# A change to a kernel

A Trainium2 kernel in Tile. Each change is traced through the code before it is run; then its result is given, and at the end why.

## The inputs

From the reference program:

~~~python
D_MODEL = 2048
BATCH = 1
SEQ = 256
DEPTH = 2
CHUNK = 64
Q_BLOCK = 128
N_MIXERS = 2
CONV_WIDTH = 31
N_HEADS = 16
QK_NOPE_DIM = 128
QK_ROPE_DIM = 64
V_HEAD_DIM = 128
Q_LORA_RANK = 512
KV_LORA_RANK = 512
D_FF = 4 * D_MODEL
ROPE_THETA = 10000.0
NORM_EPS = 1e-6
LN_EPS = 1e-5
N_CONV_LAYERS = (DEPTH + 1) // 2
N_MLA_LAYERS = DEPTH // 2
kernel_name = "hybrid_conformer_conv_mla_sqrelu_trunk"
_drawn_inputs = setup_inputs
def setup_inputs(seed: int = 0) -> dict:
    key = jax.random.key(seed)
    ks = iter(jax.random.split(key, 32))
    f32 = jnp.float32
    def dense(shape, fan_in):
        return jax.random.normal(next(ks), shape, f32) * (fan_in ** -0.5)
    def gain(shape):
        return 1.0 + 0.02 * jax.random.normal(next(ks), shape, f32)
    def bias(shape):
        return 0.02 * jax.random.normal(next(ks), shape, f32)
    Nc, Nm, D = N_CONV_LAYERS, N_MLA_LAYERS, D_MODEL
    x = jax.random.normal(next(ks), (BATCH, SEQ, D), f32)
    positions = jnp.broadcast_to(jnp.arange(SEQ, dtype=jnp.int32)[None, :], (BATCH, SEQ))
    return {
        "x": x,
        "positions": positions,
        "norm_mixer_g": gain((DEPTH, D)),
        "norm_mlp_g": gain((DEPTH, D)),
        "conv_w_pw1": dense((Nc, D, 2 * D), D),
        "conv_b_pw1": bias((Nc, 2 * D)),
        "conv_w_dw": dense((Nc, CONV_WIDTH, D), CONV_WIDTH),
        "conv_b_dw": bias((Nc, D)),
        "conv_ln_g": gain((Nc, D)),
        "conv_ln_b": bias((Nc, D)),
        "conv_w_pw2": dense((Nc, D, D), D),
        "conv_b_pw2": bias((Nc, D)),
        "mla_w_in": dense((Nm, D, Q_LORA_RANK + KV_LORA_RANK + QK_ROPE_DIM), D),
        "mla_q_norm_g": gain((Nm, Q_LORA_RANK)),
        "mla_kv_norm_g": gain((Nm, KV_LORA_RANK)),
        "mla_w_q_up": dense((Nm, Q_LORA_RANK, N_HEADS * (QK_NOPE_DIM + QK_ROPE_DIM)), Q_LORA_RANK),
        "mla_w_kv_up": dense((Nm, KV_LORA_RANK, N_HEADS * (QK_NOPE_DIM + V_HEAD_DIM)), KV_LORA_RANK),
        "mla_w_o": dense((Nm, N_HEADS * V_HEAD_DIM, D), N_HEADS * V_HEAD_DIM),
        "mlp_w1": dense((DEPTH, D, D_FF), D),
        "mlp_w2": dense((DEPTH, D_FF, D), D_FF),
        "final_norm_g": gain((D,)),
    }
def setup_inputs(seed=0):
    import zlib
    import numpy as np
    out = dict(_drawn_inputs(seed))
    spreads = {}
    factors = {'norm_mixer_g': 4.019,
     'conv_b_pw1': 4.105,
     'conv_ln_g': 3.94,
     'conv_ln_b': 4.626,
     'conv_b_pw2': 2.671,
     'mla_q_norm_g': 8.0,
     'mla_kv_norm_g': 8.0,
     'final_norm_g': 2.905}
    for name, (base, spread) in spreads.items():
        noise = np.random.default_rng([zlib.crc32(name.encode()), seed]).standard_normal(out[name].shape)
        drawn = base * np.exp(spread * noise) if base else spread * noise
        out[name] = __import__('jax').numpy.asarray(drawn.astype(out[name].dtype))
    for name, factor in factors.items():
        out[name] = (out[name] * factor).astype(out[name].dtype)
    return out
~~~

## The kernel

This version passes the check below. Parts that the changes do not touch are left out, as marked.

~~~python
import math
from contextlib import ExitStack
from fractions import Fraction
import concourse.bass as bass
import concourse.tile as tile
from concourse import mybir
from concourse._compat import with_exitstack
from concourse.masks import make_identity
F32 = mybir.dt.float32
F32R = mybir.dt.float32r
BF16 = mybir.dt.bfloat16
I32 = mybir.dt.int32
AF = mybir.ActivationFunctionType
ALU = mybir.AluOpType
AX = mybir.AxisListType
P = 128
D = 2048
KC = D // P
T = 2
S = T * P
FF = 4 * D
NB = 512
NNB = D // NB
W = 31
PAD = W - 1
H = 16
DN = 128
DR = 64
DV = 128
QR = 512
KR = 512
CHUNK = 64
HALVES = 2
PAD_CONST = 24
PAD_SMALL = 32
PAD_RIGHT = 48
PAD_KV = 8
PAD_O = 56
WB = 6
LOOK = WB // 2 - 1
LAST_PE = 22
SIDE = 2
LAST_SIDE = (3, 6, 4)
JOIN = 14
LEAD = 7
# ... lines 46 to 52 stand in the diff
LN_EPS = 1e-5
SCALE = (DN + DR) ** -0.5
NEG = -1.0e30
TWO_PI = 2.0 * math.pi
def two_pi_parts(n, bits=6):
    rest = Fraction("6.283185307179586476925286766559005768394338798750")
    parts, lsb = [], Fraction(1, 8)
    for _ in range(n):
        q = (rest // lsb) * lsb
        parts.append(float(q))
        rest -= q
        lsb /= 1 << bits
    return parts
PI_PARTS = two_pi_parts(9)
@with_exitstack
def trunk_kernel(
    ctx: ExitStack,
    tc: tile.TileContext,
    x: bass.AP,
    positions: bass.AP,
    norm_mixer_g: bass.AP,
    norm_mlp_g: bass.AP,
    conv_w_pw1: bass.AP,
    conv_b_pw1: bass.AP,
    conv_w_dw: bass.AP,
    conv_b_dw: bass.AP,
    conv_ln_g: bass.AP,
    conv_ln_b: bass.AP,
    conv_w_pw2: bass.AP,
    conv_b_pw2: bass.AP,
    mla_w_in: bass.AP,
    mla_q_norm_g: bass.AP,
    mla_kv_norm_g: bass.AP,
    mla_w_q_up: bass.AP,
    mla_w_kv_up: bass.AP,
    mla_w_o: bass.AP,
    mlp_w1: bass.AP,
    mlp_w2: bass.AP,
    final_norm_g: bass.AP,
    inv_freq: bass.AP,
    out: bass.AP,
):
    nc = tc.nc
    PSUM = bass.MemoryType.PSUM
    const = ctx.enter_context(tc.tile_pool(name="const", bufs=1))
    main = ctx.enter_context(tc.tile_pool(name="main", bufs=1))
    wpool = ctx.enter_context(tc.tile_pool(name="wpool", bufs=2))
    small = ctx.enter_context(tc.tile_pool(name="small", bufs=2))
    psum, psum_cx = {}, [ExitStack()]
    def repool(name, **banks):
        psum_cx[0].close()
        psum_cx[0] = ExitStack()
        psum.clear()
        for kind, n in banks.items():
            psum[kind] = psum_cx[0].enter_context(tc.tile_pool(name=kind + name, bufs=n, space=PSUM, reuse_waits="tile"))
    ctx.callback(lambda: psum_cx[0].close())
    const.tile([P, PAD_CONST], F32, name="pad_const")
    small.tile([P, PAD_SMALL], F32, tag="pad_small", name="pad_small", bufs=1)
    edge = ctx.enter_context(tc.tile_pool(name="edge", bufs=1, side="right"))
# ... lines 112 to 114 left out
    def nm(s):
        uid[0] += 1
        return f"{s}_{uid[0]}"
    def acc_tile():
        return psum["acc"].tile([P, NB], F32, tag="acc", name=nm("acc"))
    def tr_tile():
        return psum["tr"].tile([P, NB], F32, tag="tr", name=nm("tr")) if "tr" in psum else acc_tile()
    def load(srcs, nj):
        raw = wpool.tile([P, nj, sum(src.shape[-1] for src in srcs)], F32, tag="raw", name=nm("raw"), bufs=3)
        at = 0
        for src in srcs:
            nc.sync.dma_start(raw[:, :, at : at + src.shape[-1]], src)
            at += src.shape[-1]
        return raw
    def split_half(raw, h, eng):
        _, nj, cols = raw.shape
        js = slice(h * nj // 2, (h + 1) * nj // 2)
        hi = wpool.tile([P, nj // 2, cols], F32R, tag="hi", name=nm("hi"), bufs=WB)
        lo = wpool.tile([P, nj // 2, cols], F32R, tag="lo", name=nm("lo"), bufs=WB)
        nc.scalar.activation(hi, raw[:, js, :], AF.Copy)
        eng.tensor_tensor(lo, raw[:, js, :], hi.bitcast(F32), op=ALU.subtract)
        return hi, lo
    def split(raw, eng):
        half = raw.shape[1] // 2
        parts = [split_half(raw, h, eng) for h in range(2)]
        def at_j(j):
            hi, lo = parts[j // half]
            return hi[:, j % half, :], lo[:, j % half, :]
        return at_j
    def load_split(srcs, nj):
        return split(load(srcs, nj), nc.vector)
    def rows(w, k0, nk, c0, n):
        return w[k0 * P : (k0 + nk) * P, c0 : c0 + n].rearrange(
            "(j p) n -> p j n", p=P
        )
    def mm3(ps, sh, sl, mh, ml, start, stop):
        nc.tensor.matmul(ps, sh, mh, start=start, stop=False)
        nc.tensor.matmul(ps, sl, mh, start=False, stop=False)
        nc.tensor.matmul(ps, sh, ml, start=False, stop=stop)
    def hi_part(ps, hi, scale=1.0):
        nc.scalar.activation(hi, ps, AF.Copy, scale=scale)
    def lo_part(ps, hi, lo, scale=None):
        if scale is None:
            nc.vector.tensor_tensor(lo, ps, hi.bitcast(F32), op=ALU.subtract)
        else:
            nc.vector.scalar_tensor_tensor(
                out=lo, in0=ps, scalar=scale, in1=hi.bitcast(F32), op0=ALU.mult, op1=ALU.subtract
            )
    def rsqrt(ms, n, eps, name):
        v = small.tile([P, n], F32, tag=f"v{name}", name=nm("v"))
        y = small.tile([P, n], F32, tag=f"y{name}", name=nm("y"))
        t = small.tile([P, n], F32, tag=f"t{name}", name=nm("t"))
        nc.vector.tensor_scalar(v, ms, scalar1=eps, scalar2=None, op0=ALU.add)
        nc.scalar.activation(t, v, AF.Sqrt)
        nc.vector.reciprocal(y, t)
        nc.vector.scalar_tensor_tensor(out=t, in0=y, scalar=-0.5, in1=y, op0=ALU.mult, op1=ALU.mult)
        nc.vector.tensor_tensor(t, t, v, op=ALU.mult)
        nc.vector.scalar_tensor_tensor(out=y, in0=t, scalar=1.5, in1=y, op0=ALU.add, op1=ALU.mult)
        return y
    def warm(fn):
        w = small.tile([P, 1], F32, tag="warm", name=nm("warm"))
        nc.scalar.activation(w, ident[:, 0:1], fn)
    def keep_warm(src, n):
        pt = acc_tile()
        for i in range(n):
            nc.tensor.transpose(pt[:, i % 4 * P : (i % 4 + 1) * P], src, ident)
    def rms_rstd(ssq, n_parts, dim, name):
        ms = small.tile([P, T], F32, tag=f"ms{name}", name=nm("ms"))
        if n_parts > 1:
            nc.vector.tensor_reduce(ms, ssq, axis=AX.X, op=ALU.add)
            nc.vector.tensor_scalar(ms, ms, scalar1=1.0 / dim, scalar2=None, op0=ALU.mult)
        else:
            nc.vector.tensor_scalar(ms, ssq[:, :, 0], scalar1=1.0 / dim, scalar2=None, op0=ALU.mult)
        return rsqrt(ms, T, EPS, name)
    def to_T(src, k0, hi, lo, gain, pt=None):
        pt = pt if pt is not None else tr_tile()
        for j in range(2):
            for t in range(T):
                nc.tensor.transpose(
                    pt[:, j * S + t * P : j * S + (t + 1) * P],
                    src[:, t, (k0 + j) * P : (k0 + j + 1) * P],
                    ident,
                )
        ps = [pt[:, j * S : (j + 1) * S] for j in range(2)]
        for j in range(2):
            hi_part(ps[j], hi(k0 + j), gain[:, k0 + j : k0 + j + 1])
        for j in range(2):
            lo_part(ps[j], hi(k0 + j), lo(k0 + j), gain[:, k0 + j : k0 + j + 1])
    repool("c", acc=4, tr=1, sum=3)
    xs = main.tile([P, T, D], F32, name="xs")
    for h in range(2):
        for t in range(T):
            (nc.sync, nc.scalar)[t].dma_start(
                xs[:, t, h * (D // 2) : (h + 1) * (D // 2)],
                x[0, t * P : (t + 1) * P, h * (D // 2) : (h + 1) * (D // 2)],
# ... lines 210 to 214 left out
    def stage_rows(pool, srcs, queue):
        stage = pool.tile([P, P], F32, tag="stage", name=nm("stage"), bufs=6)
        at = 0
# ... lines 218 to 221 left out
    def turn(dst, stage):
        n = dst.shape[-1]
# ... lines 224 to 226 left out
    n_vecs, n_vecs2 = (sum(r for _, r in v) for v in (vec_rows, vec_rows2))
# ... lines 228 to 234 left out
    def right_pool(name, bufs):
        xt_cx[0].close()
        xt_cx[0] = ExitStack()
        return xt_cx[0].enter_context(tc.tile_pool(name=name, bufs=bufs, side="right", reuse_waits="tile"))
    ctx.callback(lambda: xt_cx[0].close())
    def open_xt(name):
        pool = right_pool(name, 1)
        xt[:] = [
            pool.tile([P, KC // NNB, 2 * S], F32R, name=nm("xt")) for _ in range(NNB)
        ]
    xhl = lambda k: xt[k // 4][:, k % 4, :]
    xh = lambda k: xhl(k)[:, :S]
    xl = lambda k: xhl(k)[:, S:]
    open_xt("xt0")
    scratch = main.tile([P, NB], F32, name="scratch")
    xh_kt = lambda k, t: xh(k)[:, t * P : (t + 1) * P]
    xl_kt = lambda k, t: xl(k)[:, t * P : (t + 1) * P]
    def residual_stage(last, gain, r_scale=None):
        ssq = small.tile([P, T, NNB], F32, tag="ssq", name=nm("ssq")) if last else None
        def add(n, ps, t):
            sl = slice(n * NB, (n + 1) * NB)
            if r_scale is None:
                nc.vector.tensor_tensor(xs[:, t, sl], ps[t], xs[:, t, sl], op=ALU.add)
            else:
                nc.vector.scalar_tensor_tensor(
                    out=xs[:, t, sl], in0=ps[t], scalar=r_scale[:, t : t + 1], in1=xs[:, t, sl],
                    op0=ALU.mult, op1=ALU.add,
                )
        def prepare(n, only=None):
            sl = slice(n * NB, (n + 1) * NB)
            if last:
                if gain is not None:
                    for j in range(2):
                        to_T(xs, 4 * n + 2 * j, xh, xl, gain)
                for t in range(T) if only is None else [only]:
                    nc.scalar.activation(scratch, xs[:, t, sl], AF.Square, accum_out=ssq[:, t, n : n + 1])
        return ssq, add, prepare
    def product_A(w, k_lo, nk, hi, lo, add, prepare, blocks=range(NNB), due=(), finish=None, before=None):
        due = list(due)
        for n in blocks:
            ps = [acc_tile() for _ in range(T)]
            n_end = 3 if finish is not None and n == blocks[-1] else 0
            wjs = []
            def products(u, t):
                for j in range(4):
                    k = 4 * u + j
                    mm3(ps[t], hi(k, t), lo(k, t), *wjs[u](j), k == 0, k == nk - 1)
            for u in range(nk // 4):
                wjs.append(load_split([rows(w, k_lo + 4 * u, 4, n * NB, NB)], 4))
                if u < nk // 4 - n_end:
                    for j in range(4):
                        k = 4 * u + j
                        for t in range(T):
                            mm3(ps[t], hi(k, t), lo(k, t), *wjs[u](j), k == 0, k == nk - 1)
                while due:
                    prepare(due.pop(0))
                if u == 0 and n_end:
                    before()
            if n_end:
                for t in range(T):
                    for u in range(nk // 4 - n_end, nk // 4):
                        products(u, t)
                    add(n, ps, t)
                    prepare(n, t)
                    finish(t)
            else:
                for t in range(T):
                    add(n, ps, t)
# ... lines 303 to 465 stand in the diff
        ln_g = vecs2[:, 0:KC]
        ln_b = vecs2[:, KC : 2 * KC]
        g_q = vecs2[:, 2 * KC : 2 * KC + QR // P]
        g_kv = vecs2[:, 2 * KC + QR // P :]
        NW = W * KC // 4
        w_dw = cv.tile([P, W * KC], F32, name="w_dw")
        vecs_rows = stage_rows(cv, vec_rows, nc.scalar)
        xn = cv.tile([P, T, D], F32, tag="tok", name="xn")
        b2 = cv.tile([P, D], F32, name="b2")
        cn = cv.tile([P, T, D], F32, tag="tok", name="cn")
        sh = cv.tile([P, KC, S], F32R, name="sh")
        sl_ = cv.tile([P, KC, S], F32R, name="sl_")
        stats = cv.tile([P, T, KC // 2, 6], F32, name="stats")
        UC = 2
        NU = UC * KC
        raws, wjs = {}, {}
        def conv_load(n):
            if n < NU:
                c, k = n // UC, n % UC * 8
                raws[n] = load(
                    [rows(conv_w_pw1[0], k, 8, c * P, P), rows(conv_w_pw1[0], k, 8, D + c * P, P)], 8
                )
            elif n < NU + KC // 2:
                raws[n] = load([rows(conv_w_pw2[0], 2 * (n - NU), 2, 0, 2 * NB)], 2)
        def conv_half(n, h):
            if n < NU + KC // 2:
                wjs[n, h] = split_half(raws[n], h, nc.gpsimd if 0 < n + h and (n, h) < (NU + 1, 1) else nc.vector)
        def conv_split(n):
            conv_half(n, 0)
            conv_half(n, 1)
        def conv_w(n, j):
            half = raws[n].shape[1] // 2
            hi, lo = wjs[n, j // half]
            return hi[:, j % half, :], lo[:, j % half, :]
        def conv_mm(c, k0, nk=4):
            for k in range(k0, k0 + nk):
                wh, wl = conv_w(UC * c + k // 8, k % 8)
                for b in range(2):
                    bs = slice(b * P, (b + 1) * P)
                    o = pss[c][b][:, :S]
                    nc.tensor.matmul(o, wh[:, bs], xh(k), start=k == 0, stop=False)
                    nc.tensor.matmul(o, wh[:, bs], xl(k), start=False, stop=False)
                    nc.tensor.matmul(o, wl[:, bs], xh(k), start=False, stop=k == KC - 1)
# ... lines 509 to 512 left out
        def sum_tile():
            return psum["sum"].tile([P, NB], F32, tag="sum", name=nm("sum"))
# ... lines 515 to 518 left out
        def glu(c):
            ub = ubs[c] = cv2.tile([P, PAD + S], F32, tag="ub", name=nm("ub"), bufs=3)
            (nc.vector if c == KC - 1 else nc.gpsimd).memset(ub[:, 0:PAD], 0.0)
            sg = cv2.tile([P, S], F32, tag="sg", name=nm("sg"), bufs=1)
            va, ga = pss.pop(c)
            nc.scalar.activation(sg, ga[:, :S], AF.Sigmoid, bias=b_pw1[:, KC + c : KC + c + 1])
            if c == KC - 1:
                nc.vector.scalar_tensor_tensor(
                    out=ub[:, PAD:], in0=va[:, :S], scalar=b_pw1[:, c : c + 1], in1=sg, op0=ALU.add, op1=ALU.mult
                )
            else:
                vb = cv2.tile([P, S], F32, tag="vb", name=nm("vb"), bufs=1)
                nc.scalar.activation(vb, va[:, :S], AF.Identity, bias=b_pw1[:, c : c + 1])
                nc.gpsimd.tensor_tensor(ub[:, PAD:], vb, sg, op=ALU.mult)
        def product(c, w):
            pr = cv2.tile([P, S], F32, tag="tp", name=nm("tp"), bufs=sum(LAST_SIDE))
            nc.scalar.activation(pr, ubs[c][:, w : w + S], AF.Copy, scale=tap(c, w))
            return pr
        def diag(c, w):
            dg = cv2.tile([P, P], F32, tag="dg", name=nm("dg"), bufs=LAST_PE)
            nc.scalar.activation(dg, ident, AF.Copy, scale=tap(c, w))
            return dg
        dgs, last_sum, turns = [], [], {}
        def last_products(w0, w1):
            for w in range(w0, w1):
# ... lines 544 to 546 left out
        def start_sum(c):
# ... lines 548 to 554 left out
            else:
                pcs[c] = acc_tile()[:, :S]
                o = sum_tile()[:, :S]
                last_sum.append(o)
# ... lines 559 to 562 left out
            left[c] = list(range(w + n, W))
            left[c].insert(min(JOIN, len(left[c]) - 1), None)
        def side_sum(c):
            ps = sides[c]
            step = 1
            while step < len(ps):
                for i in range(0, len(ps) - step, 2 * step):
                    nc.gpsimd.tensor_tensor(ps[i], ps[i], ps[i + step], op=ALU.add)
                step *= 2
        def dve_tap(c):
            w = left[c].pop(0)
            out = pcs[c]
            if w is None:
                nc.vector.tensor_tensor(out, out, sides[c][0], op=ALU.add)
                return
            if c == KC - 1 and w == LAST_PE + n_side(c):
                nc.vector.tensor_scalar(
                    out, ubs[c][:, w : w + S], scalar1=tap(c, w), scalar2=b_dw[:, c : c + 1],
                    op0=ALU.mult, op1=ALU.add,
                )
                return
            if not left[c]:
                if c == KC - 1:
                    half = cv2.tile([P, S], F32, tag="half", name=nm("half"), bufs=1)
                    nc.vector.scalar_tensor_tensor(
                        out=half, in0=ubs[c][:, w : w + S], scalar=tap(c, w), in1=out, op0=ALU.mult, op1=ALU.add
                    )
                    nc.vector.tensor_tensor(ca_part(c), last_sum[0], half, op=ALU.add)
                    return
                out = ca_part(c)
            nc.vector.scalar_tensor_tensor(
                out=out, in0=ubs[c][:, w : w + S], scalar=tap(c, w), in1=pcs[c], op0=ALU.mult, op1=ALU.add
            )
        def dve_taps(c, fill):
            n, last = 0, turns.get("last")
            lead = 0 if c in (0, KC - 1) else LEAD
            while sum(len(v) for v in left.values()) > rest(c):
# ... lines 600 to 613 left out
                last = turns["last"] = k
# ... lines 615 to 641 left out
        for i in range(4):
            w_rows.append(cv.tile([P, P], F32, tag="stage", name=nm("stage"), bufs=6))
# ... lines 644 to 648 left out
        with tc.manual_schedule():
# ... lines 650 to 654 left out
            for h in range(2):
                hs = slice(h * D // 2, (h + 1) * D // 2)
# ... lines 657 to 782 left out
            for m in range(NP):
# ... lines 784 to 787 left out
                for j in range(2):
                    k = 2 * m + j
                    wh, wl = conv_w(NU + m, j)
                    for b in range(2):
                        bs = slice(b * NB, (b + 1) * NB)
# ... lines 793 to 799 left out
                sl = slice(i * NB, (i + 1) * NB)
                nc.vector.tensor_tensor(xs[:, t, sl], xs[:, t, sl], b2[:, sl], op=ALU.add)
        ssq, add, prepare = residual_stage(True, g_mlp[0])
# ... lines 803 to 806 left out
    HR = DR // 2
    with tc.tile_pool(name="rt", bufs=1, reuse_waits="tile") as rt:
# ... lines 809 to 817 left out
        MAGIC = 1.5 * 2.0**23
# ... lines 819 to 822 left out
        def turns(dst, src, unit):
            nc.vector.tensor_scalar(
                dst, src, scalar1=1.0 / (TWO_PI * unit), scalar2=MAGIC, op0=ALU.mult, op1=ALU.add
# ... lines 826 to 857 left out
    ssq = mlp(0, ssq, g_mix[1])
    with ExitStack() as cx:
        at = cx.enter_context(tc.tile_pool(name="at", bufs=1, reuse_waits="tile"))
        at2 = cx.enter_context(tc.tile_pool(name="at2", bufs=2, reuse_waits="tile"))
        def rope(dst, src, t, nh, eng):
            a, b = src[:, :, 0:HR], src[:, :, HR:DR]
            cb = cos[:, t : t + 1, :].broadcast_to([P, nh, HR])
            sb = sin[:, t : t + 1, :].broadcast_to([P, nh, HR])
# ... lines 866 to 872 left out
        HG = 4
# ... lines 874 to 878 left out
        units, pieces = [], {}
        def unit(key, srcs, shape):
# ... lines 881 to 889 left out
        def q_units(g):
            hs = slice(g * HG, (g + 1) * HG)
# ... lines 892 to 906 left out
        raws, parts = {}, {}
        def u_load(n):
            if n < len(units):
                srcs, shape = units[n]
                raw = raws[n] = wpool.tile(shape, F32, tag="raw", name=nm("raw"), bufs=3)
# ... lines 912 to 919 left out
        def w_at(key, j):
            n = pieces[key]
            half = units[n][1][1] // 2
            hi, lo = parts[n, j // half]
# ... lines 924 to 974 left out
            return [gp[0].tile([P, HG, S], F32R, tag=tag + c, name=nm(tag + c)) for c in "hl"]
# ... lines 976 to 978 left out
        def kv_piece(g, i, c):
            key = ("kvu", g, i)
# ... lines 981 to 986 left out
            if c < 2:
                o = po[:, :S]
                ns = slice(c * (DN + DV), c * (DN + DV) + DN)
                for j in range(NJ):
                    wh, wl = w_at(key, j)
# ... lines 992 to 995 left out
            else:
# ... lines 997 to 999 left out
                for j in range(NJ):
                    wh, wl = (a.rearrange("p (h n) -> p h n", h=2)[:, :, DN:] for a in w_at(key, j))
                    mm3(o, kvh[:, j, ts], kvl[:, j, ts], wh, wl, j == 0, j == NJ - 1)
                nc.vector.tensor_copy(vvs[g][:, t, 2 * i * DV : 2 * (i + 1) * DV], po[:, : 2 * DV])
        def qn_piece(g, i):
            key = ("qn", g)
# ... lines 1006 to 1011 left out
            for j in range(NJ):
                wh, wl = w_at(key, j)
# ... lines 1014 to 1017 left out
        def qp_piece(g, t):
            key = ("qp", g)
# ... lines 1020 to 1022 left out
            for j in range(NJ):
                wh, wl = w_at(key, j)
# ... lines 1025 to 1029 left out
            hl = qps[g, t] = at2.tile([P, HG, 2, DR], F32R, tag="qhl", name=nm("qhl"))
# ... lines 1031 to 1043 left out
        def qp_turn(g, m):
# ... lines 1045 to 1054 left out
            hs = slice(2 * m, 2 * m + 2)
# ... lines 1056 to 1115 left out
        def o_piece(k):
# ... lines 1117 to 1120 left out
            wh, wl = w_at(("o", m), j)
            for b in range(2):
                bs = slice(b * NB, (b + 1) * NB)
                for t in range(T):
                    mm3(ps_o[b][t], oh_kt(k, t), ol_kt(k, t), wh[:, bs], wl[:, bs], k == 0, k == H - 1)
        with tc.manual_schedule():
# ... lines 1127 to 1133 left out
            ps = [[acc_tile() for _ in range(2)] for _ in range(T)]
            for k in range(KC):
# ... lines 1136 to 1140 left out
                wh, wl = w_at(("kv", u), j)
# ... lines 1142 to 1150 left out
            ps = [acc_tile() for _ in range(T)]
            for k in range(KC):
# ... lines 1153 to 1156 left out
                wh, wl = w_at(("q", u), j)
# ... lines 1158 to 1212 left out
            for g in range(NG):
                for i in range(HG):
                    h = g * HG + i
                    n = -(-len(work) // (HG - i))
                    todo, work = work[:n], work[n:]
# ... lines 1218 to 1245 left out
        ssq, add, prepare = residual_stage(True, g_mlp[1])
# ... lines 1247 to 1255 left out
    def gained(t, n):
        sl = slice(n * NB, (n + 1) * NB)
        nc.vector.tensor_tensor(xs[:, t, sl], xs[:, t, sl], fin["g"][:, sl], op=ALU.mult)
    def finish(ssq, t):
        v = small.tile([P, 1], F32, tag="msf", name=nm("ms"))
        w = small.tile([P, 1], F32, tag="wsf", name=nm("ws"))
        y = small.tile([P, 1], F32, tag="ysf", name=nm("ys"))
        q = small.tile([P, 1], F32, tag="qsf", name=nm("qs"))
        n = NNB - 1
        nc.vector.scalar_tensor_tensor(
            out=part[t], in0=ssq[:, t, n : n + 1], scalar=1.0 / D, in1=part[t], op0=ALU.mult, op1=ALU.add
        )
        n = NNB - 2
        nc.vector.tensor_scalar(v, ssq[:, t, n : n + 1], scalar1=1.0 / D, scalar2=part[t], op0=ALU.mult, op1=ALU.add)
        nc.scalar.activation(w, v, AF.Sqrt)
        nc.vector.reciprocal(y, w)
        nc.vector.scalar_tensor_tensor(out=q, in0=y, scalar=v, in1=y, op0=ALU.mult, op1=ALU.mult)
        nc.vector.tensor_scalar(q, q, scalar1=-0.5, scalar2=1.5, op0=ALU.mult, op1=ALU.add)
        nc.vector.tensor_tensor(y, y, q, op=ALU.mult)
        for n in range(NNB):
            ob = xs[:, t, n * NB : (n + 1) * NB]
            if n >= NNB // 2:
                nc.vector.scalar_tensor_tensor(
                    out=ob, in0=ob, scalar=y, in1=fin["g"][:, n * NB : (n + 1) * NB], op0=ALU.mult, op1=ALU.mult
                )
            else:
                nc.scalar.activation(ob, ob, AF.Copy, scale=y)
            nc.sync.dma_start(out[0, t * P : (t + 1) * P, n * NB : (n + 1) * NB], ob)
    part = []
    def before(ssq):
        for t in range(T):
            m = small.tile([P, 1], F32, tag="msp", name=nm("msp"))
            nc.vector.tensor_reduce(m, ssq[:, t, : NNB // 2], axis=AX.X, op=ALU.add)
            nc.vector.tensor_scalar(m, m, scalar1=1.0 / D, scalar2=EPS, op0=ALU.mult, op1=ALU.add)
            part.append(m)
            for n in range(NNB // 2):
                gained(t, n)
# ... lines 1293 to 1298 left out
def kernel(**inputs):
# ... lines 1300 to 1306 left out
    for name, a in given.items():
        arrays[f"in_{name}"] = a
        args.append(nc.dram_tensor(f"in_{name}", a.shape, mybir.dt.from_np(a.dtype), kind="ExternalInput").ap())
    args.append(nc.dram_tensor("out_0", (1, S, D), F32, kind="ExternalOutput").ap())
# ... lines 1311 to 1314 left out
~~~

## The check

Each version is built for the chip and then run in the instruction-level simulator with its race detector on. The run must end, and the outputs must be finite and agree with the reference within bounds. A version can fail by a data race, a semaphore race, a deadlock, NaN or inf, wrong values, a read of memory that it has not written, or a refusal by the build. The simulator fills memory that was never written with NaN and refuses most reads of bytes that still belong to an earlier tile. Tile gives a tile its slot at its first write; tiles of one tag take their slots in the order in which the code first writes them, while other ready work may be reordered; a deadlock over slots is found when the kernel is built.

## Change 1, to the kernel above

~~~diff
--- before.py
+++ after.py
@@ -46,7 +46,7 @@
 REST = (16, 18, 22)
 LAST_REST = (20, 17, 0)
 FILL_AT = (5, 15)
-SEVENS = (0, 2, 4, 6, 8, 10, 12)
+SEVENS = (1, 3, 5, 7, 9, 11, 12)
 N_WARM = 14
 N_WARM_LN = (8, 26, 14)
 EPS = 1e-6
@@ -303,163 +303,269 @@
                 due.append(n)
         while due:
             prepare(due.pop(0))
-    def split_part(src, eng):
-        _, nj, cols = src.shape
-        hi = wpool.tile([P, nj, cols], F32R, tag="hi", name=nm("hi"), bufs=WB)
-        lo = wpool.tile([P, nj, cols], F32R, tag="lo", name=nm("lo"), bufs=WB)
-        nc.scalar.activation(hi, src, AF.Copy)
-        eng.tensor_tensor(lo, src, hi.bitcast(F32), op=ALU.subtract)
-        return hi, lo
     NPAIR = FF // P // HALVES // 2
-    seven = lambda p: p in SEVENS
-    LAST_SEVEN = max(p for p in range(NPAIR) if seven(p))
+    LAST_SEVEN = max(SEVENS)
+    N_SEVEN = len(SEVENS)
     A11, A22, A12, S3, S1, S2, S4 = range(7)
-    def down(w, k_lo, hs, xs_add, prepare, pre, mp, finish=None, before=None):
-        for n2 in range(NNB // 2):
+    class Unit:
+        def __init__(self, src, nj, chunks):
+            self.src, self.nj, self.chunks = src, nj, chunks
+    class Chunk:
+        def __init__(self, prep, run, after=()):
+            self.prep, self.run, self.after = prep, run, after
+    def hi_lo(n):
+        return [wpool.tile([P, n, NB], F32R, tag=c, name=nm(c), bufs=WB) for c in ("hi", "lo")]
+    def split_into(parts, src):
+        nc.scalar.activation(parts[0], src, AF.Copy)
+        nc.vector.tensor_tensor(parts[1], src, parts[0].bitcast(F32), op=ALU.subtract)
+    def stream(units, todo):
+        raws, parts, late = {}, {}, []
+        def start(u):
+            if u < len(units):
+                raws[u] = load([units[u].src], units[u].nj)
+        chunks = [(u, c) for u, unit in enumerate(units) for c in range(len(unit.chunks))]
+        done = [0]
+        def prep():
+            n = done[0]
+            if n == len(chunks):
+                return
+            done[0] += 1
+            u, c = chunks[n]
+            held = late[:]
+            late.clear()
+            more = units[u].chunks[c].prep(raws[u], parts.setdefault(u, {}))
+            if more is not None:
+                late.append(more)
+            for fn in held:
+                fn()
+            if c == units[u].last_read:
+                start(u + 3)
+        for u in range(3):
+            start(u)
+        for n, (u, c) in enumerate(chunks):
+            while done[0] < min(n + WB, len(chunks)):
+                prep()
+                if todo:
+                    todo.pop(0)()
+            if done[0] == len(chunks):
+                while late:
+                    late.pop(0)()
+            chunk = units[u].chunks[c]
+            chunk.run(parts[u])
+            todo += chunk.after
+        while todo:
+            todo.pop(0)()
+    def mlp(layer, ssq, next_gain, finish=None, before=None, last_w1=None):
+        w1, w2 = mlp_w1[layer], mlp_w2[layer]
+        units, nkh = [], FF // P // HALVES
+        r2 = small.tile([P, T], F32, tag="r2", name=nm("r2"))
+        out_ssq, pre = [], []
+        def up_unit(hs, c0, u, ps, after):
+            def chunk(h):
+                def prep(raw, parts):
+                    parts[h] = hi_lo(2)
+                    split_into(parts[h], raw[:, 2 * h : 2 * h + 2, :])
+                def run(parts):
+                    if not ps:
+                        ps.extend(acc_tile() for _ in range(4))
+                    wh, wl = parts.pop(h)
+                    for j in range(2):
+                        k = 4 * u + 2 * h + j
+                        for b in range(4):
+                            bs = slice(b * P, (b + 1) * P)
+                            nc.tensor.matmul(ps[b], wh[:, j, bs], xhl(k), start=k == 0, stop=False)
+                            nc.tensor.matmul(ps[b][:, :S], wl[:, j, bs], xh(k), start=False, stop=k == KC - 1)
+                return Chunk(prep, run, after if h == 1 else [])
+            unit = Unit(rows(w1, 4 * u, 4, c0, NB), 4, [chunk(h) for h in range(2)])
+            unit.last_read = 1
+            return unit
+        def up_steps(mp, hs, p, ps, b2):
+            held = {}
+            def square():
+                v = mp.tile([P, 2, S], F32, tag="v", name=nm("v"), bufs=2)
+                for b in range(2):
+                    nc.scalar.activation(v[:, b, :], ps[2 * b2 + b][:, S:], AF.Copy)
+                for b in range(2):
+                    nc.vector.tensor_tensor(v[:, b, :], ps[2 * b2 + b][:, :S], v[:, b, :], op=ALU.add)
+                if p in SEVENS:
+                    f = mp.tile([P, 8, P], F32, tag="W", name=nm("W"), bufs=1)
+                    nc.vector.scalar_tensor_tensor(
+                        out=f[:, 0:4, :].rearrange("p (b t) n -> p b (t n)", b=2), in0=v, scalar=0.0, in1=v,
+                        op0=ALU.max, op1=ALU.mult,
+                    )
+                    nc.gpsimd.tensor_tensor(
+                        f[:, 4:6, :], f[:, 0:1, :].broadcast_to([P, 2, P]), f[:, 1:3, :], op=ALU.subtract
+                    )
+                    nc.gpsimd.tensor_tensor(f[:, 6, :], f[:, 1, :], f[:, 5, :], op=ALU.subtract)
+                    nc.gpsimd.tensor_tensor(f[:, 7, :], f[:, 3, :], f[:, 6, :], op=ALU.subtract)
+                    held["src"], shape, tag, n = f[:, 1:8, :], [P, 7, P], "s", N_SEVEN
+                else:
+                    nc.vector.scalar_tensor_tensor(out=v, in0=v, scalar=0.0, in1=v, op0=ALU.max, op1=ALU.mult)
+                    held["src"], shape, tag, n = v, [P, 2, S], "g", NPAIR - N_SEVEN
+                held["hl"] = [mp.tile(shape, F32R, tag=tag + c, name=nm(tag + c), bufs=n) for c in "hl"]
+            def part():
+                hs[p] = held["hl"]
+                split_into(hs[p], held["src"])
+            return square, part
+        def down_units(mp, hs, hf, n2):
+            last = hf == HALVES - 1
+            nssq, _, prepare = residual_stage(last, next_gain, r2)
+            if last:
+                if not out_ssq:
+                    out_ssq.append(nssq)
+                nssq = out_ssq[0]
             na, nb = 2 * n2, 2 * n2 + 1
             banks, seen = {}, set()
             outs = {(1, nb): "P2", (1, na): "Q3", (0, nb): "P4", (0, na): "Q0"}
+            tail = last and n2 == NNB // 2 - 1 and finish is not None
+            kept = []
+            def xs_add(n, src, t):
+                sl = slice(n * NB, (n + 1) * NB)
+                nc.vector.scalar_tensor_tensor(
+                    out=xs[:, t, sl], in0=src, scalar=r2[:, t : t + 1], in1=xs[:, t, sl], op0=ALU.mult, op1=ALU.add
+                )
             def mm(name, sh, sl, mh, ml, stop):
                 if name not in banks:
                     banks[name] = acc_tile()
                 mm3(banks[name], sh, sl, mh, ml, name not in seen, stop)
                 seen.add(name)
-            def plain(p, parts, n, t):
-                for k in range(2):
-                    wh, wl = parts[k]
-                    gh, gl = (a[:, k, t * P : (t + 1) * P] for a in hs[p])
-                    bs = slice((n - na) * NB, (n - na + 1) * NB)
-                    mm(outs[t, n], gh, gl, wh[:, 0, bs], wl[:, 0, bs], p == NPAIR - 1 and k == 1)
+            def plain(p, k, part, n, t):
+                gh, gl = (a[:, k, t * P : (t + 1) * P] for a in hs[p])
+                bs = n - na
+                mm(outs[t, n], gh, gl, part[0][:, bs, :], part[1][:, bs, :], p == NPAIR - 1 and k == 1)
             def early():
                 s1, s5 = (mp.tile([P, NB], F32, tag="v", name=nm("v"), bufs=2) for _ in range(2))
                 uv = mp.tile([P, 2, NB], F32, tag="W", name=nm("W"), bufs=1)
                 u, v = uv[:, 0, :], uv[:, 1, :]
-                nc.scalar.activation(s1, banks["P1"], AF.Copy)
-                nc.scalar.activation(s5, banks["Q5"], AF.Copy)
-                nc.vector.tensor_tensor(u, s1, banks["Q6"], op=ALU.subtract)
-                nc.vector.tensor_tensor(v, u, banks["Q7"], op=ALU.subtract)
-                xs_add(nb, s1, 1)
-                xs_add(nb, v, 0)
-                nc.gpsimd.tensor_tensor(u, s5, u, op=ALU.subtract)
-                nc.gpsimd.tensor_tensor(v, s5, v, op=ALU.subtract)
-                xs_add(na, u, 1)
-                xs_add(na, v, 0)
-            last = finish is not None and n2 == NNB // 2 - 1
-            kept = []
-            for p in range(NPAIR):
-                raw = load([rows(w, k_lo + 2 * p, 2, na * NB, 2 * NB)], 2)
-                if seven(p):
-                    x = raw.rearrange("p j (b n) -> p (j b) n", b=2)
-                    tt = mp.tile([P, 2, NB], F32, tag="T", name=nm("T"), bufs=1)
-                    nc.vector.tensor_tensor(tt, x[:, 0:1, :].broadcast_to([P, 2, NB]), x[:, 1:3, :], op=ALU.add)
-                    one = split_part(x[:, 1:2, :], nc.vector)
-                    t13 = split_part(tt, nc.vector)
-                    for i in range(2):
-                        nc.vector.tensor_tensor(tt[:, i, :], tt[:, 0, :], x[:, 2 + i, :], op=ALU.add)
-                    two = split_part(x[:, 2:4, :], nc.vector)
-                    t24 = split_part(tt, nc.vector)
-                    gh, gl = hs[p]
-                    for name, f, part, i in (
-                        ("P1", A11, one, 0), ("Q5", S1, t13, 0), ("Q7", S3, t13, 1), ("Q6", S2, t24, 0),
-                        ("P4", A22, t24, 1), ("P2", A12, two, 1), ("Q3", S4, two, 0),
-                    ):
-                        mm(name, gh[:, f, :], gl[:, f, :], part[0][:, i, :], part[1][:, i, :],
-                           p == LAST_SEVEN and name in ("P1", "Q5", "Q6", "Q7"))
-                    if p == LAST_SEVEN:
-                        early()
-                else:
-                    parts = [split_half(raw, h, nc.vector) for h in range(2)]
-                    if last and p > LAST_SEVEN:
-                        kept.append((p, parts))
-                    else:
-                        for t in range(T):
-                            for n in (na, nb):
-                                plain(p, parts, n, t)
-                    if p > LAST_SEVEN and pre:
-                        prepare(pre.pop(0))
-            if last:
-                before()
+                def first():
+                    nc.scalar.activation(s1, banks["P1"], AF.Copy)
+                    nc.scalar.activation(s5, banks["Q5"], AF.Copy)
+                    nc.vector.tensor_tensor(u, s1, banks["Q6"], op=ALU.subtract)
+                    nc.vector.tensor_tensor(v, u, banks["Q7"], op=ALU.subtract)
+                def second():
+                    xs_add(nb, s1, 1)
+                    xs_add(nb, v, 0)
+                    nc.gpsimd.tensor_tensor(u, s5, u, op=ALU.subtract)
+                    nc.gpsimd.tensor_tensor(v, s5, v, op=ALU.subtract)
+                def third():
+                    xs_add(na, u, 1)
+                    xs_add(na, v, 0)
+                return [first, second, third]
+            def end():
+                for t, n in ((0, nb), (1, nb), (1, na), (0, na)):
+                    xs_add(n, banks[outs[t, n]], t)
+                if last:
+                    pre.extend((prepare, n) for n in (na, nb))
+            def finale():
+                before(nssq)
                 for t in range(T):
                     for n in (nb, na):
                         for p, parts in kept:
-                            plain(p, parts, n, t)
+                            for k in range(2):
+                                plain(p, k, parts[k], n, t)
                         xs_add(n, banks[outs[t, n]], t)
                         prepare(n, t)
-                    finish(t)
-            else:
-                for t, n in ((0, nb), (1, nb), (1, na), (0, na)):
-                    xs_add(n, banks[outs[t, n]], t)
-                pre += [na, nb]
-        if finish is None:
-            while pre:
-                prepare(pre.pop(0))
-    def mlp(layer, ssq, next_gain, finish=None, before=None, last_w1=None):
+                    finish(nssq, t)
+            def next_prepare():
+                if pre:
+                    fn, n = pre.pop(0)
+                    fn(n)
+            def plain_unit(p):
+                def chunk(k):
+                    def prep(raw, parts):
+                        parts[k] = hi_lo(2)
+                        split_into(parts[k], raw[:, k, :].rearrange("p (b n) -> p b n", b=2))
+                    def run(parts):
+                        if tail and p > LAST_SEVEN:
+                            if k == 0:
+                                kept.append((p, parts))
+                            if p == NPAIR - 1 and k == 1:
+                                finale()
+                            return
+                        for t in range(T):
+                            for n in (na, nb):
+                                plain(p, k, parts[k], n, t)
+                    after = []
+                    if k == 1 and p > LAST_SEVEN + 1:
+                        after = [next_prepare]
+                    if k == 1 and p == NPAIR - 1 and not tail:
+                        after = after + [end]
+                    return Chunk(prep, run, after)
+                return [chunk(k) for k in range(2)], 1
+            def seven_unit(p):
+                x, tt = [], []
+                gh_gl = lambda f: (a[:, f, :] for a in hs[p])
+                def run(names):
+                    def fn(parts):
+                        for name, f, key, i in names:
+                            part = parts[key]
+                            mm(name, *gh_gl(f), part[0][:, i, :], part[1][:, i, :],
+                               p == LAST_SEVEN and name in ("P1", "Q5", "Q6", "Q7"))
+                    return fn
+                def one(raw, parts):
+                    x.append(raw.rearrange("p j (b n) -> p (j b) n", b=2))
+                    tt.append(mp.tile([P, 2, NB], F32, tag="T", name=nm("T"), bufs=1))
+                    parts["one"] = hi_lo(1)
+                    nc.vector.tensor_tensor(
+                        tt[0], x[0][:, 0:1, :].broadcast_to([P, 2, NB]), x[0][:, 1:3, :], op=ALU.add
+                    )
+                    split_into(parts["one"], x[0][:, 1:2, :])
+                def two(raw, parts):
+                    parts["two"] = hi_lo(2)
+                    split_into(parts["two"], x[0][:, 2:4, :])
+                def t13(raw, parts):
+                    parts["t13"] = hi_lo(2)
+                    split_into(parts["t13"], tt[0])
+                    for i in range(2):
+                        nc.vector.tensor_tensor(tt[0][:, i, :], tt[0][:, 0, :], x[0][:, 2 + i, :], op=ALU.add)
+                def t24(raw, parts):
+                    parts["t24"] = hi_lo(2)
+                    return lambda: split_into(parts["t24"], tt[0])
+                return [
+                    Chunk(one, run([("P1", A11, "one", 0)])),
+                    Chunk(two, run([("Q3", S4, "two", 0), ("P2", A12, "two", 1)])),
+                    Chunk(t13, run([("Q5", S1, "t13", 0), ("Q7", S3, "t13", 1)])),
+                    Chunk(
+                        t24, run([("Q6", S2, "t24", 0), ("P4", A22, "t24", 1)]),
+                        [lambda: todo_early()] if p == LAST_SEVEN else [],
+                    ),
+                ], 2
+            def todo_early():
+                todo[:0] = early()
+            made = []
+            for p in range(NPAIR):
+                chunks, last_read = seven_unit(p) if p in SEVENS else plain_unit(p)
+                unit = Unit(rows(w2, hf * nkh + 2 * p, 2, na * NB, 2 * NB), 2, chunks)
+                unit.last_read = last_read
+                made.append(unit)
+            return made
         with ExitStack() as cx:
             mp = cx.enter_context(tc.tile_pool(name=f"mp{layer}", bufs=1, reuse_waits="tile"))
-            nkh = FF // P // HALVES
-            r2 = small.tile([P, T], F32, tag="r2", name=nm("r2"))
-            nssq = None
+            todo = []
+            def norm():
+                r = rms_rstd(ssq, NNB, D, "n")
+                nc.vector.tensor_tensor(r2, r, r, op=ALU.mult)
             for hf in range(HALVES):
-                hs = []
+                hs = {}
                 for g in range(nkh // 4):
-                    ps = [acc_tile() for _ in range(4)]
-                    c0 = (hf * nkh + 4 * g) * P
+                    ps = []
                     for u in range(KC // 4):
-                        wj = load_split([rows(mlp_w1[layer], 4 * u, 4, c0, NB)], 4)
-                        for j in range(4):
-                            k = 4 * u + j
-                            wh, wl = wj(j)
-                            for b in range(4):
-                                bs = slice(b * P, (b + 1) * P)
-                                nc.tensor.matmul(ps[b], wh[:, bs], xhl(k), start=k == 0, stop=False)
-                                nc.tensor.matmul(ps[b][:, :S], wl[:, bs], xh(k), start=False, stop=k == KC - 1)
-                    for b2 in range(2):
-                        p = 2 * g + b2
-                        v = mp.tile([P, 2, S], F32, tag="v", name=nm("v"), bufs=2)
-                        for b in range(2):
-                            o = ps[2 * b2 + b]
-                            nc.scalar.activation(v[:, b, :], o[:, S:], AF.Copy)
-                            nc.vector.tensor_tensor(v[:, b, :], o[:, :S], v[:, b, :], op=ALU.add)
-                        if seven(p):
-                            f = mp.tile([P, 8, P], F32, tag="W", name=nm("W"), bufs=1)
-                            nc.vector.scalar_tensor_tensor(
-                                out=f[:, 0:4, :].rearrange("p (b t) n -> p b (t n)", b=2), in0=v, scalar=0.0, in1=v,
-                                op0=ALU.max, op1=ALU.mult,
-                            )
-                            nc.gpsimd.tensor_tensor(
-                                f[:, 4:6, :], f[:, 0:1, :].broadcast_to([P, 2, P]), f[:, 1:3, :], op=ALU.subtract
-                            )
-                            nc.gpsimd.tensor_tensor(f[:, 6, :], f[:, 1, :], f[:, 5, :], op=ALU.subtract)
-                            nc.gpsimd.tensor_tensor(f[:, 7, :], f[:, 3, :], f[:, 6, :], op=ALU.subtract)
-                            src, shape, tag = f[:, 1:8, :], [P, 7, P], "s"
-                            n_tag = sum(seven(q) for q in range(NPAIR))
-                        else:
-                            nc.vector.scalar_tensor_tensor(out=v, in0=v, scalar=0.0, in1=v, op0=ALU.max, op1=ALU.mult)
-                            src, shape, tag = v, [P, 2, S], "g"
-                            n_tag = sum(not seven(q) for q in range(NPAIR))
-                        gh, gl = (
-                            mp.tile(shape, F32R, tag=tag + c, name=nm(tag + c), bufs=n_tag) for c in "hl"
-                        )
-                        nc.scalar.activation(gh, src, AF.Copy)
-                        nc.vector.tensor_tensor(gl, src, gh.bitcast(F32), op=ALU.subtract)
-                        hs.append((gh, gl))
-                if hf == 0:
-                    r = rms_rstd(ssq, NNB, D, "n")
-                    nc.vector.tensor_tensor(r2, r, r, op=ALU.mult)
-                if hf == HALVES - 1 and last_w1 is not None:
-                    last_w1()
-                nssq, _, prepare = residual_stage(hf == HALVES - 1, next_gain, r2)
-                def xs_add(n, src, t):
-                    sl = slice(n * NB, (n + 1) * NB)
-                    nc.vector.scalar_tensor_tensor(
-                        out=xs[:, t, sl], in0=src, scalar=r2[:, t : t + 1], in1=xs[:, t, sl], op0=ALU.mult, op1=ALU.add
-                    )
-                down(
-                    mlp_w2[layer], hf * nkh, hs, xs_add, prepare if hf == HALVES - 1 else lambda *a: None, [], mp,
-                    finish=(lambda t: finish(nssq, t)) if finish is not None and hf == HALVES - 1 else None,
-                    before=lambda: before(nssq),
-                )
-            return nssq
+                        after = []
+                        if u == KC // 4 - 1:
+                            (sa, pa), (sb, pb) = (up_steps(mp, hs, 2 * g + b2, ps, b2) for b2 in range(2))
+                            after = [sa, sb, pa, pb]
+                            if g == nkh // 4 - 1 and hf == 0:
+                                after.append(norm)
+                            if g == nkh // 4 - 1 and hf == HALVES - 1 and last_w1 is not None:
+                                after.append(last_w1)
+                        units.append(up_unit(hs, (hf * nkh + 4 * g) * P, u, ps, after))
+                for n2 in range(NNB // 2):
+                    units += down_units(mp, hs, hf, n2)
+            with tc.manual_schedule():
+                stream(units, todo)
+            for fn, n in pre:
+                fn(n)
+            return out_ssq[0]
     with ExitStack() as cx:
         cv = cx.enter_context(tc.tile_pool(name="cv", bufs=1, reuse_waits="tile"))
         cv2 = cx.enter_context(tc.tile_pool(name="cv2", bufs=2, reuse_waits="tile"))
~~~

### Trace

1. The diff, hunk by hunk.
   - `SEVENS` goes from (0,2,4,6,8,10,12) to (1,3,5,7,9,11,12). It stays at seven entries, with maximum 12.
   - `split_part`, `seven` and `down` go. `Unit`, `Chunk`, `hi_lo`, `split_into` and `stream` arrive, using tags `raw` (bufs 3) and `hi`/`lo` (bufs WB = 6).
   - `mlp` is rebuilt as a list of units run under `tc.manual_schedule()`. It uses `mp` tags v(2), W(1), T(1), sh/sl(7), gh/gl(9) and PSUM `acc`.

2. Constants. FF/P = 64, nkh = 32, NPAIR = 16. `N_SEVEN` = 7, so nine pairs are plain: 0,2,4,6,8,10,13,14,15. Tag g has bufs 9 and tag s has bufs 7, as many as each half creates.

3. Units. Each half has 8 groups × 4 up units of 2 chunks. Then come two `down_units` lists of 16 units, with 9·2+7·4 = 46 chunks each. `hi_lo(n)` allocates [P,n,NB] with n at most 2, which is 4 KiB. The old `split_half` of a [P,4,512] raw gave [P,2,512], the same maximum. SBUF does not grow.

4. Does the `hi` ring of 6 deadlock under program order? At chunk n, the inner loop prepares until done = min(n+6, len). For n=0 it prepares chunks 0..5. At n=1 it prepares chunk 6, which reuses slot 0, read by chunk 0's run already issued. In the middle, chunk n+5 takes the slot of chunk n-1, already run. The kept chunks need care. In the tail, p = 13,14,15 give 6 chunks, held to `finale` at the last chunk. When chunk len-6 (p=13, k=0) is reached, done rises to len, so its last prep takes the slot of chunk len-7 (p=12's `t24`), which ran one iteration before. Six kept parts fit six slots.

5. The deferred `t24` split. `t24` prep allocates `parts["t24"]` by `tile()` and returns a lambda, held in `late`. The next prep call does `held = late[:]`, runs its own prep and then fires the held lambda. The first write of the `t24` hi tile therefore comes after the next chunk's hi write. Slots follow first writes, so `t24` and its successor swap order in the ring. Suppose `t24` is chunk c and the successor is c+1. Write order is c+1, then c. Chunk c+1 takes the slot of chunk c-6, and c takes that of c-5. Prep of c+1 occurs at n = c+1-5 = c-4, when chunks through c-5 have run. Both freed slots are therefore free.

6. Are the swapped slots safe in later turns? The slot held by c+1 is the older one, and the next writer c+6 wants that slot. Prep of c+6 occurs at n = c+1, before chunk c+1's run. If Tile takes slots as a strict ring, c+6 would wait on c+1's run, which is issued after it, and the in-order ScalarE and VectorE streams might hold back work needed. With a free pool, `t24`'s slot is free at that point, since chunk c ran at n = c. The page on Tile's pipeline names "allocate slots from free pool", so any released slot serves.

7. Could the allocation order instead be the cause? Total live at prep of c+6: chunks c+1..c+5, five slots, so one is free, namely that of c. Under free-pool allocation this closes. With the deferral at n = c-4, chunks c-4..c-1 hold four and the two new ones make six.

8. Does the deferred split write before its run? `t24` as chunk c is prepared at n = c-5 and fires at n = c-4, before run c. If it were the final prep, `if done[0] == len(chunks)` flushes `late`. Closed.

9. What does the deferred lambda read? It reads `tt[0]`, written in `t13` by the two additions. `tt[0]` index 0 becomes x0+x1+x2, since `x[:,0:1]+x[:,1:3]` gives (x0+x1, x0+x2), and then i=0 gives tt0 = x0+x1+x2. Then i=1 gives tt1 = tt0+x3. These are the removed code's own lines, in the same order after the t13 split.

10. Tag T has bufs 1. The next seven's `one` writes a new T. For pair 11 followed by 12, the chunk after `t24`(11) is `one`(12). Inside prep, `held` is taken, then `units[u].chunks[c].prep` runs `one`(12), which allocates T and emits `tensor_tensor(tt[0], ...)` on VectorE. Only afterwards does `for fn in held: fn()` emit the `t24`(11) split, which reads the old T tile. Is there a plain unit between? `SEVENS` holds 11 and 12 adjacent, so there is none. For 1,3,5,7,9 the next unit is plain (2,4,6,8,10) and touches no T.

11. The adjacency on the machine. T(12)'s first write needs the one slot, whose release depends on all accessors of T(11). Those include the held `split_into(parts["t24"], tt[0])`: a ScalarE Copy and a VectorE subtract issued later in code. Under `tc.manual_schedule()` the order is the code's, and VectorE is strict FIFO. The write of T(12) would wait for a VectorE subtract behind it on the same queue. If the builder instead placed the release at the last access traced so far, the later read would touch bytes that belong to T(12). The printed Tile notes say a release depends on all accessors, which gives a cycle that the build finds. This happens in the first `down_units` list at p = 12, on every schedule.

12. Could list order avert it? `late.append(more)` happens after `held` is taken. The `t24`(11) prep appends, returns, and the next `prep()` is u+1, c=0, the `one` of 12. Between them the loop may pop `todo`, which never touches `late`. The flush at `done[0] == len(chunks)` is not met in the middle. Whether `tc.manual_schedule` really keeps code order is not printed, but its name and the hand-ordered `prep`/`run` rest on it. If the scheduler could reorder, the held read could be lifted ahead, provided its hi/lo slots (tag order: `one`(12) writes first) do not bind. `one`'s hi is first written before `t24`'s hi in code, and lo of `one` is first written before lo of `t24`, but neither of `one`'s writes reads T.

13. Remaining tags. v has bufs 2: `sa`, `sb`, `pa`, `pb` pop one per prep. The plain pair's v is read in `part`, after both squares. Group g's pairs are 2g and 2g+1, one v each, so two slots hold. W has bufs 1: one seven per group, save group 6 with pairs 12 (seven) and 13 (plain), again one. For `early`, s1, s5 and uv come after all squares of the half.

14. PSUM. `ps` for group g+1 is four acc tiles first written at its first run, while group g's are read by `square` in `todo`. After chunk n of group g, the next iteration preps one and pops `sa`, then runs chunk n+1 with new banks. `sb` pops an iteration later. With eight acc banks, four are spare and this holds; the bank count for `mlp` is in left-out lines. In the down phase the seven banks P1..Q7 plus `Q0` make eight. `Q0` is first used by plain pair 0, while the last group's four banks still drain through `sa` and `sb`. Pair 0, k=0 runs with `sa` popped; `outs` asks P4, P2, Q3, Q0, four banks, leaving the rest for pair 1, run after `sb`. Closed for eight banks.

15. hs timing. `hs[15]` is set by `pb`, needed at p = 15. `hs[0]` is old. Closed. `r2` is written by `norm`, before `early`'s `xs_add`. Closed.

16. Forecast. The single T slot at pairs 11 and 12 is the only fault met, certain in code order: a new T is written before the old T's last read is issued. The build should find the slot cycle; a stale read is the lesser alternative.

Verdict before the run: it deadlocks (chance of passing: 10 in 100).

### Result

The version deadlocked.

~~~text
DeadlockException: Deadlock detected!
Tile T_830_5893 (needed by I-5896, InstTensorTensor from kernel.py::509) is waiting for a slot of tag 'T' of pool 'mp0' (bufs=1); all of that tag's slots are held by T_820_5843.
Tile raw_837_5926 (needed by I-5927, InstDMACopy from kernel.py::126) is waiting for a slot of tag 'raw' of pool 'wpool' (bufs=3); all of that tag's slots are held by raw_812_5794, raw_819_5838, raw_827_5871.
If the tiles on a line above must be live at the same time, raise bufs= for their tag or give some of them another tag.
  line 1417, in kernel: with tile.TileContext(nc) as tc:
~~~

## Trying a fix

Steps 10 to 12 found it: T_830 is pair 12's tile, held off by T_820 of pair 11; raw_837 only follows, since raw_812 feeds pair 12. Pair 11 must split at once. The tail's `todo` and the second `residual_stage` call also need mending.

~~~diff
--- before.py
+++ after.py
@@ -410,9 +410,10 @@
         def down_units(mp, hs, hf, n2):
             last = hf == HALVES - 1
-            nssq, _, prepare = residual_stage(last, next_gain, r2)
-            if last:
-                if not out_ssq:
-                    out_ssq.append(nssq)
-                nssq = out_ssq[0]
+            if last and out_ssq:
+                nssq, prepare = out_ssq
+            else:
+                nssq, _, prepare = residual_stage(last, next_gain, r2)
+                if last:
+                    out_ssq.extend((nssq, prepare))
             na, nb = 2 * n2, 2 * n2 + 1
             banks, seen = {}, set()
@@ -458,4 +459,8 @@
                     pre.extend((prepare, n) for n in (na, nb))
             def finale():
+                while todo:
+                    todo.pop(0)()
+                while pre:
+                    next_prepare()
                 before(nssq)
                 for t in range(T):
@@ -521,5 +526,7 @@
                 def t24(raw, parts):
                     parts["t24"] = hi_lo(2)
-                    return lambda: split_into(parts["t24"], tt[0])
+                    if p + 1 not in SEVENS:
+                        return lambda: split_into(parts["t24"], tt[0])
+                    split_into(parts["t24"], tt[0])
                 return [
                     Chunk(one, run([("P1", A11, "one", 0)])),
~~~

Pair 11's last T reads now precede pair 12's write, with no added space. Two hidden faults close too: both column halves fill one `ssq`, and `finale` first drains `todo` and `pre`, because the last six chunks prepare nothing and so pop nothing. Otherwise `before` reads unwritten sums and `early` adds after the output. The acc bank count and left-out callers remain the risk. Chance of passing: 77 in 100.

The patched version passed the check.

The run confirms that splitting pair 11 at once removes the slot cycle; the patched version was not run on a chip. The patch cures the fault and gives up only the deferral of `t24` at pair 11. The `ssq` and `finale` hunks were not tested alone, so they are not proven. "the last six chunks prepare nothing and so pop nothing" is false of the first of them: before it runs, one last prep pops `todo_early`.

## Why change 1 failed

A tile gets its slot at its first write, and the slot comes free only after every access of the tile that held it. With `bufs=1`, the old tile's last read must therefore be issued before the new tile's first write. The rule comes from the settled behaviour of Tile, and the message bears it out. Before the change, `t24 = split_part(tt, nc.vector)` read the tile before the next pair began, and no two sevens were adjacent.

On a chip. The build stops while the instructions are being ordered, so no program exists and nothing reaches a chip.

The trace in hindsight. The trace's forecast was right. Steps 10 and 11 decided it, and the result settles step 12's doubt about code order. Step 13 is false in one detail: "one seven per group, save group 6" misses group 7, pairs 14 and 15, which has none; one W slot still suffices.

Step 16's "the only fault met" overlooks two more that the printed code shows, which no run tested alone. `residual_stage` is called twice for the last half, so the second `prepare` fills an `ssq` other than `out_ssq[0]`. Once `done[0] == len(chunks)`, `todo` is popped no more until the chunks have run, so in the tail `early`'s steps follow `finale`. The patched version mends both.

Step 14 rested on left-out bank counts. Step 6 rested on slots being taken from a free pool, and the patched version, which still defers `t24` at every other seven, built and passed.

To carry over. When a change defers a tile's last read into a later callback, count the first writes of that tag that the new order issues before the callback. Under a manual schedule, if the callback's read stands behind such a write on the same engine, each of them must find a free slot while the old tile still holds its own; with `bufs=1`, a single such write ahead of the callback is then already a cycle, as it is where two sevens are neighbours.
